# A change to a kernel

A Trainium2 kernel in raw Bass. Each change is traced through the code before it is run; then its result is given, and at the end why.

## The inputs

From the reference program:

~~~python
D_MODEL = 1024
BATCH = 1
SEQ = 256
DEPTH = 1
RET_HEADS = 4
RET_DK = 64
RET_DV = 128
RET_CHUNK = 128
RET_THETA = 10000.0
MOBA_HEADS = 8
MOBA_DH = 64
MOBA_BLOCK = 256
MOBA_TOPK = 3
MOBA_Q_CHUNK = 16
ROPE_THETA = 500000.0
ROPE_DIM = MOBA_DH // 4
RET_QK_W = RET_HEADS * RET_DK
RET_V_W = RET_HEADS * RET_DV
MOBA_W = MOBA_HEADS * MOBA_DH
D_MIX = RET_V_W + MOBA_W
D_IN = 2 * RET_QK_W + 2 * RET_V_W + 3 * MOBA_W
SPLITS = [int(v) for v in np.cumsum([RET_QK_W, RET_QK_W, RET_V_W, RET_V_W, MOBA_W, MOBA_W])]
N_EXPERTS = 32
TOP_K = 4
D_EXPERT = D_MODEL
SWIGLU_LIMIT = 7.0
SWIGLU_ALPHA = 1.702
MOE_BLOCK = 256
RMS_EPS = 1e-5
GN_EPS = 1e-6
NEG_INF = -1e30
kernel_name = "hybrid_retention_moba_moe_layer"
_drawn_inputs = setup_inputs
def setup_inputs(seed: int = 0) -> dict:
    key = jax.random.key(seed)
    ks = jax.random.split(key, 13)
    f32 = jnp.float32
    nrm = lambda k, shape, scale: jax.random.normal(k, shape, f32) * scale
    return {
        "x": nrm(ks[0], (BATCH, SEQ, D_MODEL), 1.0),
        "norm1_w": 1.0 + nrm(ks[1], (DEPTH, D_MODEL), 0.02),
        "w_in": nrm(ks[2], (DEPTH, D_MODEL, D_IN), D_MODEL ** -0.5),
        "ret_norm_w": 1.0 + nrm(ks[3], (DEPTH, RET_V_W), 0.02),
        "w_out": nrm(ks[4], (DEPTH, D_MIX, D_MODEL), D_MIX ** -0.5),
        "norm2_w": 1.0 + nrm(ks[5], (DEPTH, D_MODEL), 0.02),
        "w_router": nrm(ks[6], (DEPTH, D_MODEL, N_EXPERTS), D_MODEL ** -0.5),
        "b_router": nrm(ks[7], (DEPTH, N_EXPERTS), 0.01),
        "w1": nrm(ks[8], (DEPTH, N_EXPERTS, D_MODEL, 2 * D_EXPERT), D_MODEL ** -0.5),
        "b1": nrm(ks[9], (DEPTH, N_EXPERTS, 2 * D_EXPERT), 0.01),
        "w2": nrm(ks[10], (DEPTH, N_EXPERTS, D_EXPERT, D_MODEL), D_EXPERT ** -0.5),
        "b2": nrm(ks[11], (DEPTH, N_EXPERTS, D_MODEL), 0.01),
        "final_norm_w": 1.0 + nrm(ks[12], (D_MODEL,), 0.02),
    }
def setup_inputs(seed=0):
    import zlib
    import numpy as np
    out = dict(_drawn_inputs(seed))
    spreads = {}
    factors = {'b1': 8.0, 'b2': 8.0, 'final_norm_w': 2.884}
    for name, (base, spread) in spreads.items():
        noise = np.random.default_rng([zlib.crc32(name.encode()), seed]).standard_normal(out[name].shape)
        drawn = base * np.exp(spread * noise) if base else spread * noise
        out[name] = jnp.asarray(drawn.astype(out[name].dtype))
    for name, factor in factors.items():
        out[name] = (out[name] * factor).astype(out[name].dtype)
    return out
~~~

## The kernel

This version passes the check below. Parts that the changes do not touch are left out, as marked.

~~~python
import concourse.bass as bass
from concourse import mybir
from contextlib import ExitStack
F32 = mybir.dt.float32
BF16 = mybir.dt.bfloat16
I32 = mybir.dt.int32
ALU = mybir.AluOpType
ACT = mybir.ActivationFunctionType
AX = mybir.AxisListType
P = 128
SEQ = 256
T = SEQ // P
D = 1024
C = D // P
RET_HEADS, RET_DK, RET_DV = 4, 64, 128
MOBA_HEADS, MOBA_DH, MOBA_ROPE = 8, 64, 16
D_IN = 3072
E = 32
TOPK = 4
F = 1024
SLOTS = 64
ROUNDS = SEQ // SLOTS
BANK = 512
LIMIT, ALPHA = 7.0, 1.702
RMS_EPS, GN_EPS = 1e-5, 1e-6
SLOTS_1M = 24
SLOT_COLS = 2048
PAIRS = SLOTS_1M // 2
WIN_COLS = SLOT_COLS // C
WIN_CHUNKS = D_IN // WIN_COLS
WOUT_CHUNKS = C // 2
HEAD_CHUNKS = WIN_CHUNKS + WOUT_CHUNKS
W1_CHUNKS = C // 2
W2_CHUNKS = C // 4
STEP_CHUNKS = W1_CHUNKS + W2_CHUNKS
ROUND_CHUNKS = E * STEP_CHUNKS
PEEL = 6
UNROLL = 12
ITERS = (E - PEEL - 2) // UNROLL
TURNS = UNROLL * STEP_CHUNKS // PAIRS
LAST = E - 1
BIAS_STEP, RESID_STEP, READ_STEP = 14, 20, 22
LAST_PARTS = [(0, 2), (2, 3), (3, 4)]
END_HALVES = [(LAST, W1_CHUNKS), (LAST, W1_CHUNKS + 1), (E, 0)]
assert PEEL + ITERS * UNROLL + 2 == E and TURNS * PAIRS == UNROLL * STEP_CHUNKS
SENTINEL = 3.0e38
LT_BANK, LOGIT_BANK = (3, 0), (2, 6)
TURN0_BANK = (5, 3)
CUTS = {0: (1024, 2048), 1: (2048,), 2: (2048,), 3: (2048,), 4: (1024, 2048), 5: (2048,), 6: (2048,), 7: (2048,), 8: (2048,),
        10: (2048,)}
SPLIT = [(PEEL, 0), (PEEL, 2)]
MOVED, AHEAD = 3, 3 + PAIRS
DEAL = 4
WARM_X, WARM_WIN = 26, 12
DGE_SCRATCH = 1024
RQ, RK, RV, RG, MQ, MK, MV = 0, 256, 512, 1024, 1536, 2048, 2560
CHUNK_COL = [MQ, MK, MQ + 256, MK + 256, MV, MV + 256, RQ, RK, RV, RV + 256, RG, RG + 256]
FIRST_ORDER = [0, 1, 2, 3, 4, 5, 10, 11, 6, 8, 9, 7]
WOUT_ORDER = [2, 3, 0, 1]
KEPT_PARTS = [("ident", P), ("slot", 2 * SLOTS), ("row", E)]
HEAD_PARTS = [("before", P), ("causal", P), ("decay", RET_HEADS * SEQ), ("ret_cos", T * RET_DK), ("ret_sin", T * RET_DK),
              ("moba_cos", T * MOBA_ROPE), ("moba_sin", T * MOBA_ROPE)]
KEPT_COLS = sum(n for _, n in KEPT_PARTS)
HEAD_COLS = sum(n for _, n in HEAD_PARTS)
LATE_PARTS = [("wr", C * E), ("logits", T * (E + TOPK)), ("marked", T * (E + TOPK)), ("expl", T * E), ("brb", E)]
def col(e):
    return slice(e, e + 1) if isinstance(e, int) else bass.ds(e, 1)
def half_cols(half):
    return slice(half * BANK, (half + 1) * BANK)
def local_expert(i, j):
    return i * UNROLL + j
def step_chunks(j):
    return W1_CHUNKS if j == 0 else W2_CHUNKS if j == E else STEP_CHUNKS
def down_chunk(j, k):
    return k if j == E else k - W1_CHUNKS
def place_in_stream(j, k):
    return k if j == 0 else j * STEP_CHUNKS - W2_CHUNKS + k
def pair_of(j, k):
    return place_in_stream(j, k) % PAIRS
def doubled(j, k):
    return PEEL <= j < PEEL + UNROLL
def turned_half(w, half):
    return w.rearrange("p (i h s) -> p h i s", h=2, s=4)[:, half, :, :]
def cut_count(g, n):
    return sum(len(cuts) for at, cuts in CUTS.items() if at < g) + n + 1
def pair_count(r, i, j, k):
    g = place_in_stream(j, k)
    per_round = len(range(g % PAIRS, ROUND_CHUNKS - 1, PAIRS))
    if g % PAIRS in {pair_of(j, k) for j in (PEEL, PEEL + 1) for k in range(1, STEP_CHUNKS, 2)}:
        in_loop = ITERS * TURNS
        return 16 * (r * (per_round - in_loop) + (g // PAIRS + 1) - (in_loop if j >= PEEL + UNROLL else 0))
    return 16 * (r * per_round + i * TURNS + (g // PAIRS + 1))
def layer_kernel(nc, x, norm1_w, w_in, ret_norm_w, w_out, norm2_w, w_router, b_router,
# ... lines 94 to 98 left out
    w1_v = w1.rearrange("l e (q p s) n -> (l e) q p (s n)", p=P, s=DEAL)
    w2_v = w2.rearrange("l e (p s) n -> (l e) p (s n)", p=P)
    ctx = ExitStack()
    with ctx:
# ... lines 103 to 107 left out
        PS = ctx.enter_context(nc.psum_tensor("PS", [P, 8 * BANK], F32))
        def bank(b, n=1):
            return PS[:, b * BANK:(b + n) * BANK]
# ... lines 111 to 121 left out
        n2w = sb("n2w", [P, C])
# ... lines 123 to 132 left out
        c_at, at = {}, 0
        for name, n in KEPT_PARTS:
            c_at[name] = cst[:, at:at + n]
            at += n
        at = 0
        for name, n in HEAD_PARTS:
            c_at[name] = head_cst[:, at:at + n]
            at += n
        at = 0
        for name, n in LATE_PARTS:
            c_at[name] = late[:, at:at + n]
            at += n
        ident, before, causal = (c_at[n] for n in ("ident", "before", "causal"))
# ... lines 146 to 152 left out
        resid_v = resid[:, :, :].rearrange("p t (q i s) -> p t q s i", q=C // DEAL, s=DEAL)
        def x_cols(t, c):
            return resid_v[:, t, c // DEAL, c % DEAL, :]
# ... lines 156 to 176 left out
        gh = work[:, 0:512].rearrange("p (c s) -> p c s", c=C)
# ... lines 178 to 190 left out
        gx = g_sb
# ... lines 192 to 206 left out
        split_in = {at: sem(f"split_in{at[0]}_{at[1]}") for at in SPLIT}
# ... lines 208 to 280 left out
        rows0a_ready = sem("rows0a_ready")
        rows0b_ready = sem("rows0b_ready")
        gather0_done = sem("gather0_done")
# ... lines 284 to 288 left out
        gh0_ready = sem("gh0_ready")
        gh_ready = sem("gh_ready")
# ... lines 291 to 304 left out
        def read_most(eng, at, r, i, j):
            if isinstance(r, int) and local_expert(i, j) == READ_STEP:
                eng.wait_ge(most_ready, 1)
                read[at] = eng.value_load(most_i[0:1, 0:1], min_val=0, max_val=SEQ)
# ... lines 309 to 328 left out
        def _(sp):
            def load_win(j, c0, c1, done):
                dst = ring[:, j, :].rearrange("p (c n) -> p c n", c=C)
                cols = slice(CHUNK_COL[j], CHUNK_COL[j] + WIN_COLS)
                sp.dma_start(dst[:, c0:c1, :], win_v[:, c0:c1, cols]).then_inc(done, 16)
# ... lines 334 to 347 left out
            for q in range(C // DEAL):
                sp.dma_start(n2w[:, DEAL * q:DEAL * (q + 1)], norm2_w[0, DEAL * q * P:DEAL * (q + 1) * P]
                             .rearrange("(p s) -> p s", s=DEAL)).then_inc(small_in, 16)
            sp.dma_start(retw, ret_norm_w.broadcast_to([P, 512])).then_inc(retw_in, 16)
            sp.dma_start(brb, b_router.broadcast_to([P, E])).then_inc(small_in, 16)
            sp.dma_start(wr.rearrange("p (q s) n -> p q (s n)", s=DEAL),
                         w_router.rearrange("l (q p s) n -> p (l q) (s n)", p=P, s=DEAL)).then_inc(small_in, 16)
# ... lines 355 to 364 left out
                e, d = local_expert(i, j), pair_of(j, k)
                dst = ring[:, 2 * d:2 * d + 2, :].rearrange("p a n -> p (a n)")
                if j == E and k == W2_CHUNKS - 1:
                    for part, (a, b) in enumerate(LAST_PARTS):
                        sp.dma_start(dst[:, a * D:b * D], w2_half(e - 1, k)[:, a * D:b * D]).then_inc(last_in[part], 16)
                elif (j, k) in END_HALVES:
                    src = w2_half(e - 1, down_chunk(j, k))
                    sp.dma_start(dst[:, 0:2 * D], src[:, 0:2 * D]).then_inc(half_in[END_HALVES.index((j, k))], 16)
                    sp.dma_start(dst[:, 2 * D:], src[:, 2 * D:]).then_inc(pair_full[d], 16)
                elif j < E and k < W1_CHUNKS:
                    sp.dma_start(dst, w1_half(e, k)).then_inc(pair_full[d], 16)
                else:
                    sp.dma_start(dst, w2_half(e - 1, down_chunk(j, k))).then_inc(pair_full[d], 16)
            for g in FIRST_ORDER:
                if g == 10:
                    sp.wait_ge(decayed_ready, RET_HEADS)
                    sp.wait_ge(chunk_used, WIN_CHUNKS)
                elif g == 11:
                    sp.wait_ge(probT_ready, MOBA_HEADS)
                    sp.wait_ge(pv_done, 4)
                    sp.wait_ge(ret_done, RET_HEADS)
                    for v in range(2):
                        sp.dma_start(b1_sb[v * E:(v + 1) * E, :], b1[0, :, v * F:(v + 1) * F]).then_inc(late_in, 16)
                    sp.dma_start(b2_sb, b2[0, :, :]).then_inc(late_in, 16)
                    sp.wait_ge(gated, T)
                elif g == 8:
                    sp.wait_ge(retT_done, 2)
                elif g == 9:
                    sp.wait_ge(retT_done, 2)
                    sp.wait_ge(chunk_used, HEAD_CHUNKS - 2)
                else:
                    sp.wait_ge(chunk_used, min(2 * g + 2, HEAD_CHUNKS))
                if g == MOVED:
                    d = pair_of(0, g)
                    sp.dma_start(ring[:, 2 * d, :], w1_half(0, g)[:, 0:SLOT_COLS]).then_inc(pair_full[d], 16)
                    sp.dma_start(ring[:, 2 * d + 1, :], w2_half(1, 1)[:, SLOT_COLS:]).then_inc(ahead_in, 16)
                elif g < W1_CHUNKS:
                    load(0, 0, 0, g)
                else:
                    load(0, 0, 1 + (g - W1_CHUNKS) // STEP_CHUNKS, (g - W1_CHUNKS) % STEP_CHUNKS)
            moved_src = w1_half(0, MOVED)[:, SLOT_COLS:]
# ... lines 406 to 412 stand in the diff
                d = pair_of(j, k)
                sp.dma_start(ring[:, 2 * d, :], w2_half(j - 1, down_chunk(j, k))[:, 0:SLOT_COLS]).then_inc(pair_full[d], 16)
            def load_cut(j, k, freed):
                e, d = local_expert(0, j), pair_of(j, k)
                src = w1_half(e, k) if k < W1_CHUNKS else w2_half(e - 1, down_chunk(j, k))
                dst = ring[:, 2 * d:2 * d + 2, :].rearrange("p a n -> p (a n)")
                at = 0
                for n, cut in enumerate(CUTS[freed]):
                    sp.wait_ge(early_used, cut_count(freed, n))
                    sp.dma_start(dst[:, at:cut], src[:, at:cut]).then_inc(early_in[freed], 16)
                    at = cut
                sp.wait_ge(chunk_used, HEAD_CHUNKS + freed + 1)
                sp.dma_start(dst[:, at:], src[:, at:]).then_inc(pair_full[d], 16)
            def step_loads(r, i, j):
                for k in range(step_chunks(j)):
                    g = place_in_stream(j, k)
                    if isinstance(r, int) and i == 0 and (j, k - k % 2) in SPLIT:
                        sp.wait_ge(chunk_used, HEAD_CHUNKS + g - PAIRS + 1)
                        dst = ring[:, 2 * pair_of(j, k):2 * pair_of(j, k) + 2, :].rearrange("p a n -> p (a n)")
                        done = pair_full[pair_of(j, k - 1)] if k % 2 else split_in[(j, k)]
                        sp.dma_start(dst, w1_half(local_expert(i, j), k)).then_inc(done, 16)
                        continue
                    if doubled(j, k):
                        if k % 2:
                            sp.wait_ge(chunk_used, r * ROUND_CHUNKS + i * (UNROLL * STEP_CHUNKS)
                                       + (HEAD_CHUNKS + g - PAIRS + 1))
                            load_two(i, j, k - 1)
                        continue
                    if isinstance(r, int) and g == AHEAD:
                        load_ahead_rest(j, k)
                        continue
                    if isinstance(r, int) and g - PAIRS in CUTS:
                        load_cut(j, k, g - PAIRS)
                        continue
                    if g < PAIRS:
                        if isinstance(r, int):
                            continue
                        sp.wait_ge(chunk_used, r * ROUND_CHUNKS + HEAD_CHUNKS)
                    else:
                        sp.wait_ge(chunk_used, r * ROUND_CHUNKS + i * (UNROLL * STEP_CHUNKS)
                                   + (HEAD_CHUNKS + g - PAIRS + 1))
# ... lines 454 to 457 left out
            with sp.If(most_v > SLOTS):
# ... lines 459 to 462 left out
            sp.dma_start(fnw, final_norm_w.rearrange("(a n) -> a n", a=1).broadcast_to([P, D])).then_inc(fnw_in, 16)
# ... lines 464 to 468 left out
        def _(act):
# ... lines 470 to 483 left out
            def take_proj(j):
                act.wait_ge(chunk_used, j + 1)
                c0 = CHUNK_COL[j]
                for t in range(T):
                    ins = nc.scalar.activation(nat[:, t, c0:c0 + WIN_COLS],
                                               bank(4 + j % 2)[:, t * WIN_COLS:(t + 1) * WIN_COLS], ACT.Copy,
# ... lines 490 to 496 left out
                                             bias=stat[:, 8 + 2 * (h % 2) + t:9 + 2 * (h % 2) + t],
                                             scale=MOBA_DH ** -0.5,
                                             accum_out=stat[:, 12 + 2 * (h % 2) + t:13 + 2 * (h % 2) + t]
                                             ).then_inc(exp_ready, 1)
            act.wait_ge(rstd_ready, 1)
            for j in range(6):
                take_proj(j)
            exps(0)
            take_proj(6)
            exps(1)
            take_proj(7)
            exps(2)
            take_proj(8)
            exps(3)
            take_proj(9)
            take_proj(10)
            take_proj(11)
            act.wait_ge(nat_ready, WIN_CHUNKS)
            for t in range(T):
                nc.scalar.activation(gsig[:, t, :], nat[:, t, RG:RG + 512], ACT.Sigmoid).then_inc(siglu_ready, 1)
            act.wait_ge(gnvar_ready, 1)
            nc.scalar.activation(gn_rstd[:, :], gn_rstd[:, :], ACT.Sqrt).then_inc(gnstd_ready, 1)
            def square_x2(t, half, ready):
                act.wait_ge(x2_ready, ready)
                act.wait_ge(sumsq_ready, T + 2 * t + half)
                at = 36 + 2 * t + half
                nc.scalar.activation(dump, resid[:, t, half_cols(half)], ACT.Square, scale=1.0 / 32.0,
                                     accum_out=stat[:, at:at + 1]).then_inc(sumsq_ready, 1)
            def std_x2(t):
                act.wait_ge(var_ready, 2 + t)
                nc.scalar.activation(stat[:, 4 + t:5 + t], stat[:, 2 + t:3 + t], ACT.Sqrt).then_inc(std_ready, 1)
            square_x2(0, 0, 1)
            square_x2(0, 1, 1)
            std_x2(0)
            for b in range(2):
                act.wait_ge(h2T_done, b + 1)
                nc.scalar.activation(h2T[:, 0, 4 * b:4 * b + 4, :], bank(b).rearrange("p (c n) -> p c n", c=4),
                                     ACT.Copy).then_inc(h2T0_ready, 1)
            square_x2(1, 0, 2)
            act.wait_ge(h2T_done, 3)
            nc.scalar.activation(h2T[:, 1, 0:4, :], bank(6).rearrange("p (c n) -> p c n", c=4),
                                 ACT.Copy).then_inc(h2T1a_ready, 1)
# ... lines 539 to 545 stand in the diff
                                     bias=stat[:, 20 + t:21 + t]).then_inc(topexp_ready, 1)
            def take_rows(n):
                act.wait_ge(sig_ready, n)
                act.wait_ge(glin_ready, n)
                act.wait_ge(rows_done, n)
                nc.scalar.activation(gx, bank(4), ACT.Copy).then_inc(rows_ready, 1)
            act.wait_ge(rows_done, 1)
            nc.scalar.activation(gx1, bank(4), ACT.Copy).then_inc(rows_ready, 1)
            def expert_act(r, i, j):
                n = r * E + local_expert(i, j)
                read_most(act, "act", r, i, j)
                if j < E:
                    act.wait_ge(gate_ready, n + 1)
                    nc.scalar.activation(s_sb, g_sb, ACT.Sigmoid, scale=ALPHA).then_inc(sig_ready, 1)
                if j < LAST and not (isinstance(r, int) and j == 0):
                    take_rows(n + 1)
                if j == LAST:
                    act.wait_ge(actT_done, n + 1)
                    nc.scalar.activation(aT_last, bank(4).rearrange("p (c n) -> p c n", c=4), ACT.Copy
                                         ).then_inc(actT_ready, 1)
                    act.wait_ge(chunk_used, down_done(j, n))
                    nc.scalar.activation(y_sb, bank(5), ACT.Copy).then_inc(y_ready, 1)
                    return
                if j == E:
                    nc.scalar.activation(stat[:, 61:62], stat[:, 62:63], ACT.Sqrt)
                    act.wait_ge(chunk_used, down_done(j, n))
                    nc.scalar.activation(y_last, bank(1), ACT.Copy).then_inc(y_ready, 1)
                    return
                if j > 0:
                    act.wait_ge(chunk_used, down_done(j, n))
                    nc.scalar.activation(y_sb, bank(5), ACT.Copy).then_inc(y_ready, 1)
                if j < E:
                    act.wait_ge(actT_done, n + 1)
                    nc.scalar.activation(aT, bank(5).rearrange("p (c n) -> p c n", c=4), ACT.Copy
                                         ).then_inc(actT_ready, 1)
            run_experts(act, expert_act, 0)
            with act.If(read["act"] > SLOTS):
                with act.Fori(1, ROUNDS) as r:
                    take_rows(r * E)
                    run_experts(act, expert_act, r)
                act.wait_ge(combined, 4 * ROUNDS * E)
# ... lines 587 to 597 left out
            nc.scalar.activation(resid[:, 1, half_cols(0)], resid[:, 1, half_cols(0)], ACT.Copy,
# ... lines 599 to 602 left out
        def _(dve):
# ... lines 604 to 612 left out
            def w_cols(w, c0):
                return w[:, c0:c0 + 4].unsqueeze(2).broadcast_to([P, 4, P])
            dve.wait_ge(n1wT_done, 1)
            link(nc.vector.tensor_copy(n1w[:, :], bank(6)[:, 0:C]))
            for b in range(4):
                t, c0 = b // 2, 4 * (b % 2)
                dve.wait_ge(xT_done, b + 1)
                nc.vector.tensor_tensor(hT[:, t, c0:c0 + 4, :], bank(b).rearrange("p (c n) -> p c n", c=4),
                                        w_cols(n1w, c0), ALU.mult).then_inc(hT_ready, 1)
# ... lines 622 to 628 left out
            def rope(j):
# ... lines 630 to 637 left out
                for t in range(T):
                    v = nat[:, t, CHUNK_COL[j]:CHUNK_COL[j] + WIN_COLS].rearrange("p (h d) -> p h d", h=heads)
                    swapped = scr[:, 0:heads * dim].rearrange("p (h d) -> p h d", h=heads)
                    def table(tab, a, b):
                        return tab[:, t, a:b].unsqueeze(1).broadcast_to([P, heads, b - a])
# ... lines 643 to 654 left out
            def turn_qk(j, tile):
                dve.wait_ge(roped, j + 1)
                c0 = CHUNK_COL[j]
                for i in range(4):
                    for b in range(4):
                        src = nat[32 * i:32 * i + 32, :, c0:c0 + WIN_COLS].rearrange("p t (a b n) -> p t a b n", a=2, b=4)
# ... lines 661 to 663 left out
            def mask_max(g):
                for h in (2 * g, 2 * g + 1):
# ... lines 666 to 669 left out
                    nc.vector.tensor_tensor(pdiag, diag, causal.unsqueeze(1).broadcast_to([P, 2, P]), ALU.add)
# ... lines 671 to 761 left out
            dve.wait_ge(small_in, 16 * (C // DEAL + 3))
            nc.vector.tensor_tensor(wr, wr, n2w[:, :].unsqueeze(2).broadcast_to([P, C, E]),
                                    ALU.mult).then_inc(wr_ready, 1)
            def rms_var(t):
                dve.wait_ge(sumsq_ready, T + 2 * t + 2)
                at = 36 + 2 * t
                nc.vector.scalar_tensor_tensor(stat[:, 2 + t:3 + t], stat[:, at:at + 1], RMS_EPS, stat[:, at + 1:at + 2],
# ... lines 769 to 775 left out
            def make_bsel0():
                nc.vector.tensor_copy(bsel0, row_id[0:2 * E, 0:1].broadcast_to([2 * E, SLOTS])
                                      ).then_inc(bsel_ready, 1)
            def make_bsel(e):
                nc.vector.tensor_copy(bsel, row_id[0:2 * E, col(e)].broadcast_to([2 * E, SLOTS])
# ... lines 781 to 805 left out
            x2_cols = resid[:, 1, half_cols(1)].rearrange("p (i s) -> p i s", s=DEAL)
            sum_cols = bank(7).rearrange("p (i s) -> p i s", s=DEAL)
# ... lines 808 to 818 left out
            def make_pick_tile(e, t):
                return nc.vector.tensor_scalar(pick[:, t, :], slot_id[:, 0:SLOTS], place[:, t, col(e)],
# ... lines 821 to 843 left out
            def take_gather(n):
                dve.wait_ge(gather_done, n)
                rows = gh1 if isinstance(n, int) and n == 1 else gh
                nc.vector.tensor_tensor(rows.rearrange("p (h c) s -> p h c s", h=2),
                                        bank(4).rearrange("p (c h s) -> p h c s", c=4, h=2),
                                        n2w[:, :].rearrange("p (h c) -> p h c", h=2).unsqueeze(3)
                                        .broadcast_to([P, 2, 4, SLOTS]), ALU.mult).then_inc(gh_ready, 1)
# ... lines 851 to 856 left out
            def expert_dve(r, i, j):
                e = local_expert(i, j)
                n = r * E + e
                if j == E:
                    return
                read_most(dve, "dve", r, i, j)
                first = isinstance(r, int) and j == 0
                second = isinstance(r, int) and j == 1
                third = isinstance(r, int) and j == 2
                if not third:
                    make_pickg(e)
                if j < LAST and not first:
                    dve.wait_ge(bias_done, n + 1)
                    make_bsel(e + 1)
                    dve.wait_ge(rows_done, n)
                    make_pick(e + 1)
                if third:
                    take_put(n)
                    make_pickg(e)
                if second:
                    dve.wait_ge(gatesT_done, 1)
                    nc.vector.tensor_copy(gatesT, bank(7)[0:E, 0:SEQ]).then_inc(gatesT_ready, 1)
                dve.wait_ge(chunk_used, up_done(j, n))
                gate_bank, lin_bank = (bank(2), bank(3)) if second else (bank(0), bank(1))
                nc.vector.tensor_scalar(g_sb, gate_bank, LIMIT, None, ALU.min).then_inc(gate_ready, 1)
                nc.vector.tensor_scalar(a_sb, lin_bank, LIMIT, -LIMIT, ALU.min, ALU.max).then_inc(lin_ready, 1)
                dve.wait_ge(gate_ready, n + 1)
                dve.wait_ge(lin_ready, n + 1)
                nc.vector.scalar_tensor_tensor(a_sb, a_sb, 1.0, g_sb, ALU.add, ALU.mult).then_inc(glin_ready, 1)
                dve.wait_ge(glin_ready, n + 1)
                dve.wait_ge(sig_ready, n + 1)
                nc.vector.tensor_tensor(a_sb, a_sb, s_sb, ALU.mult).then_inc(act_ready, 1)
                if j == LAST:
                    take_last_put(n + 1)
                    return
                if not first:
                    take_gather(n + 1)
                if not second:
                    take_put(n + 1)
            def softmax(t):
                dve.wait_ge(topexp_ready, t + 1)
                link(nc.vector.scalar_tensor_tensor(gates[:, t, 0:E], marked[:, t, 0:E], SENTINEL, expl[:, t, :],
                                                    ALU.is_equal, ALU.mult))
# ... lines 900 to 915 stand in the diff
            softmax(0)
            softmax(1)
            link(nc.vector.reduce_max(most[:, :], bank(2)[:, T * E:(T + 1) * E], AX.X))
            nc.vector.tensor_copy(most_i[:, :], most[0:1, :]).then_inc(most_ready, 1)
            take_gather(1)
            run_experts(dve, expert_dve, 0)
            with dve.If(read["dve"] > SLOTS):
                with dve.Fori(1, ROUNDS) as r:
                    dve.wait_ge(pick_ready, r * E)
                    dve.wait_ge(pickg_ready, r * E)
                    nc.vector.tensor_scalar(place[:, :, :], place[:, :, :], -float(SLOTS), None,
                                            ALU.add).then_inc(place_ready, 1)
                    dve.wait_ge(place_ready, r)
                    dve.wait_ge(bias_done, r * E)
                    make_pick(0)
                    make_bsel(0)
                    take_gather(r * E)
                    run_experts(dve, expert_dve, r)
                dve.wait_ge(combined, 4 * ROUNDS * E)
            def final_reciprocal(t):
                dve.wait_ge(std_ready, 4 + t)
                nc.vector.reciprocal(stat[:, 6 + t:7 + t], stat[:, 4 + t:5 + t]).then_inc(rstd_ready, 1)
                dve.wait_ge(rstd_ready, 2 + t)
            dve.wait_ge(pick_ready, E)
            dve.wait_ge(fnw_in, 16)
            dve.wait_ge(combined, 4 * E - 1)
            nc.vector.tensor_tensor(resid[:, 1, half_cols(0)], bank(6), fnw[:, half_cols(0)],
                                    ALU.mult).then_inc(fnw_mixed, 1)
            final_reciprocal(0)
            for half in range(2):
                cols = half_cols(half)
                nc.vector.scalar_tensor_tensor(resid[:, 0, cols], bank(2 + half), stat[:, 6:7], fnw[:, cols],
                                               ALU.mult, ALU.mult).then_inc(out_ready, 1)
            final_reciprocal(1)
            nc.vector.scalar_tensor_tensor(resid[:, 1, half_cols(1)], bank(7), stat[:, 7:8], fnw[:, half_cols(1)],
                                           ALU.mult, ALU.mult).then_inc(out_ready, 1)
        @block.tensor
        def _(pe):
            mm = nc.tensor.matmul
            def keep_warm(times):
                for _ in range(times):
# ... lines 957 to 960 left out
            def transpose_x(t, half):
                pe.wait_ge(x_in[half if t == 0 else 2], 16)
                for c in range(4):
                    cols = slice((4 * half + c) * P, (4 * half + c + 1) * P)
                    last = nc.tensor.transpose(bank(2 * t + half)[:, c * P:(c + 1) * P], resid[:, t, cols], ident)
# ... lines 966 to 971 left out
            def project_part(j, t, c0, c1):
                w = ring[:, j, :].rearrange("p (c n) -> p c n", c=C)
                for c in range(c0, c1):
# ... lines 975 to 1004 left out
            def scores(g):
                pair = (2 * g, 2 * g + 1)
                rows = [slice(0, 64), slice(64, 128)]
                if g:
                    pe.wait_ge(masked, 2 * g)
                for h in pair:
                    q, k = qkT[rows[h % 2], 4 + h // 2, :], qkT[rows[h % 2], 8 + h // 2, :]
                    mm(bank(h % 2)[:, 0:P], q[:, 0:P], k[:, 0:P], start=True, stop=True)
                for h in pair:
                    q, k = qkT[rows[h % 2], 4 + h // 2, :], qkT[rows[h % 2], 8 + h // 2, :]
# ... lines 1015 to 1022 left out
            def prob_v(g):
# ... lines 1024 to 1027 left out
                for a, b, key, block, first, end in ((0, P, 0, 0, True, True), (P, SEQ, 0, 1, True, False),
                                                     (P, SEQ, 1, 2, False, True)):
                    for h in (2 * g, 2 * g + 1):
                        v = nat[:, key, MV + h * MOBA_DH:MV + (h + 1) * MOBA_DH]
                        last = mm(bank(3)[64 * (h % 2):64 * (h % 2) + 64, a:b], v,
                                  probT[:, h % 2, block * P:(block + 1) * P], start=first, stop=end)
# ... lines 1034 to 1044 left out
            def ret_v(h):
                pe.wait_ge(decayed_ready, h + 1)
                cols = slice(h * RET_DV, (h + 1) * RET_DV)
                v = nat[:, :, RV + h * RET_DV:RV + (h + 1) * RET_DV]
                mm(bank(0)[:, cols], decayed[:, h % 2, 0:P], v[:, 0, :], start=True, stop=True)
                mm(bank(1)[:, cols], decayed[:, h % 2, P:2 * P], v[:, 0, :], start=True, stop=False)
                mm(bank(1)[:, cols], decayed[:, h % 2, 2 * P:3 * P], v[:, 1, :], start=False,
# ... lines 1052 to 1090 left out
            def transpose_ret():
                pe.wait_ge(nat_ready, WIN_CHUNKS)
                pe.wait_ge(ret_ready, T)
                for i in range(2):
                    for a in range(2):
                        for t in range(T):
                            cols = (2 * i + a) * P
                            last = nc.tensor.transpose(bank(4 + i)[:, a * SEQ + t * P:a * SEQ + (t + 1) * P],
                                                       ret[:, t, cols:cols + P], ident)
                    last.then_inc(retT_done, 1)
            pe.wait_ge(pv_taken, 4)
            for s, pair in enumerate(WOUT_ORDER[0:2]):
                pe.wait_ge(head_full[WIN_CHUNKS + s], 16)
                for c in (2 * pair, 2 * pair + 1):
                    for t in range(T):
                        if s == 1 and c % 2 == 1 and t == 1:
                            transpose_ret()
                        last = wout(s, c, t)
                        if s == 0 and c % 2 == 0 and t == 0:
                            ret_v(2)
                            ret_v(3)
                last.then_inc(chunk_used, 1)
            pe.wait_ge(retT_ready, 2)
            for s in (2, 3):
                pe.wait_ge(head_full[WIN_CHUNKS + s], 16)
            last_c = [(s, c) for s in (2, 3) for c in (2 * WOUT_ORDER[s], 2 * WOUT_ORDER[s] + 1)]
            for s, c in last_c:
                last = wout(s, c, 0)
            last.then_inc(wout_done, 1)
            def bias(n, sel=bsel, b0=0, start=True):
                pe.wait_ge(bsel_ready, n + 1)
                for half in range(2):
                    for v in range(2):
                        last = mm(bank(b0 + v)[64 * half:64 * half + 64, :], sel[v * E:(v + 1) * E, :],
                                  turned_half(b1_sb[v * E:(v + 1) * E, :], half), start=start, stop=False)
                last.then_inc(bias_done, 1)
            def transpose_x2(t, out, c0, c1, ready):
                pe.wait_ge(x2_ready, ready)
                for c in range(c0, c1):
                    last = nc.tensor.transpose(out[:, (c - c0) * P:(c - c0 + 1) * P], x_cols(t, c), ident)
                last.then_inc(h2T_done, 1)
            def logits_part(t, c0, c1):
                for c in range(c0, c1):
                    g = c % 4
                    last = mm(bank(LT_BANK[t])[g * E:(g + 1) * E, 0:P], wr[:, c, :], h2T[:, t, c, :],
                              start=(c < 4), stop=(c >= 4))
                return last
            def turn_logits(t):
                pe.wait_ge(lT_ready, t + 1)
                mm(bank(LOGIT_BANK[t])[:, 0:E], lT[:, t, :], row_id, start=True, stop=True).then_inc(logits_done, 1)
# ... lines 1141 to 1150 stand in the diff
            for s, c in last_c[0:3]:
                wout_col(s, c, 1, 0)
            for b in range(2):
                transpose_x2(0, bank(b), 4 * b, 4 * b + 4, 1)
            s, c = last_c[3]
            wout_col(s, c, 1, 0).then_inc(wout_half_done, 1)
            s, c = last_c[0]
            wout_col(s, c, 1, 1)
            pe.wait_ge(wr_ready, 1)
            pe.wait_ge(h2T0_ready, 2)
            logits_part(0, 0, 8).then_inc(lT_done, 1)
            s, c = last_c[1]
            wout_col(s, c, 1, 1).then_inc(chunk_used, 1)
            turn_logits(0)
            for s, c in last_c[2:4]:
                last = wout_col(s, c, 1, 1)
            last.then_inc(chunk_used, 1)
            transpose_x2(1, bank(6), 0, 4, 2)
            pe.wait_ge(member_ready, 1)
            mm(bank(2)[:, 0:E], before_w[:, :], member[:, 0, :], start=True, stop=True).then_inc(prefix0_done, 1)
            transpose_x2(1, bank(4), 4, 6, 3)
            transpose_x2(1, bank(5), 6, 8, 4)
            pe.wait_ge(h2T1a_ready, 1)
            logits_part(1, 0, 4)
            pe.wait_ge(h2T1b_ready, 1)
            logits_part(1, 4, 6)
            pe.wait_ge(h2T1b_ready, 2)
            logits_part(1, 6, 8).then_inc(lT_done, 1)
            turn_logits(1)
            pe.wait_ge(pick0_ready, 1)
            for half in range(2):
                gather0_rows(0, half)
            pe.wait_ge(member_ready, T)
            mm(bank(2)[:, E:2 * E], ones_w[:, :], member[:, 0, :], start=True, stop=False)
            mm(bank(2)[:, E:2 * E], before_w[:, :], member[:, 1, :], start=False, stop=True)
            mm(bank(2)[:, 2 * E:3 * E], ones_w[:, :], member[:, 0, :], start=True, stop=False)
            mm(bank(2)[:, 2 * E:3 * E], ones_w[:, :], member[:, 1, :], start=False, stop=True).then_inc(prefix_done, 1)
            pe.wait_ge(late_in, 48)
            bias(0, bsel0)
# ... lines 1190 to 1197 stand in the diff
                pe.wait_ge(pickg_ready, n)
                for t in range(T):
                    last = nc.tensor.transpose(out[:, t * P:(t + 1) * P], pickg[:, t, :], ident)
                last.then_inc(put_done, 1)
            def gather_rows(n):
                pe.wait_ge(pick_ready, n + 1)
                for t in range(T):
                    for half in range(2):
                        last = mm(bank(4)[64 * half:64 * half + 64, :], pick[:, t, :], resid[:, t, half_cols(half)],
                                  start=(t == 0), stop=(t == T - 1))
                last.then_inc(rows_done, 1)
            def turn_rows(n):
                pe.wait_ge(rows_ready, n)
                rows = gx1 if isinstance(n, int) and n == 1 else gx
                gx_v = rows.rearrange("p (i s) -> p s i", s=DEAL)
                for c in range(4):
                    last = nc.tensor.transpose(bank(4)[:, c * P:(c + 1) * P], gx_v[:, c, :], ident)
                last.then_inc(gather_done, 1)
            def combine(put, y, tiles, start=False, halves=(0, 1)):
                for t in tiles:
                    for half in halves:
                        rows = slice(64 * half, 64 * half + 64)
                        last = mm(bank(2 + 4 * t + half), put[rows, t * P:(t + 1) * P], y[rows, :],
                                  start=start, stop=False, skip_group_check=True)
                        last.then_inc(combined, 1)
            def wait_early(r, g):
                if isinstance(r, int) and g - PAIRS in CUTS and g != AHEAD:
                    pe.wait_ge(early_in[g - PAIRS], 16 * len(CUTS[g - PAIRS]))
            def up(r, i, j, first):
                second = isinstance(r, int) and j == 1
                third = isinstance(r, int) and j == 2
                rows, b0 = (gh1, 2) if second else (gh, 0)
                if second:
                    pe.wait_ge(most_ready, 1)
                for q in range(W1_CHUNKS):
                    d = pair_of(j, q)
                    if isinstance(r, int) and i == 0 and (j, q - q % 2) in SPLIT:
                        if q % 2:
                            pe.wait_ge(pair_full[pair_of(j, q - 1)], pair_count(r, i, j, q - 1))
                        else:
                            pe.wait_ge(split_in[(j, q)], 16)
                    elif not (doubled(j, q) and q % 2):
# ... lines 1240 to 1245 stand in the diff
                        moved = first and q == MOVED and c % 2 == 1
                        if moved:
                            pe.wait_ge(moved_in, 16)
                            pe.wait_ge(moved_end_in, 16)
                        w = moved_w if moved else ring[:, 2 * d + c % 2, :]
                        for v in range(2):
                            for half in range(2):
                                at = v * F + half * BANK
                                last = mm(bank(b0 + v)[64 * half:64 * half + 64, :], rows[:, c, :], turned_half(w[:, v * F:(v + 1) * F], half),
                                          start=(second and c == 0), stop=(c == C - 1))
                                if isinstance(r, int) and (c % 2) * SLOT_COLS + at + BANK in CUTS.get(g, ()):
                                    last.then_inc(early_used, 1)
                        if first and c == C - 2:
                            turn_rows(1)
                    last.then_inc(chunk_used, 1)
                    if first and q == 2:
                        gather_rows(1)
                    if second and q == 0:
                        turn_act(0, bank(5))
                    if second and q == 1:
                        put_transposes(1, bank(4))
                    if second and q == 2:
                        transpose_gates()
                        bias(1, bsel, 2, False)
                    if third and q == 2:
                        pe.wait_ge(gatesT_ready, 1)
                        combine(putb, y_sb, (0, 1), True)
                        put_transposes(2, bank(4))
            def down_part(j, k, c0, c1, aT_n, out):
                d, h = pair_of(j, k), down_chunk(j, k)
                for c in range(c0, c1):
                    for half in range(2):
                        cols = (c % 2) * D + half * BANK
                        last = mm(out[64 * half:64 * half + 64, :], aT_n[:, c, 64 * h:64 * h + 64],
                                  ring[:, 2 * d + c // 2, cols:cols + BANK],
                                  start=(h == 0 and c == 0), stop=(h == 1 and c == 3))
                return last
            def down(r, i, j, k):
                if not (doubled(j, k) and k % 2):
                    pe.wait_ge(pair_full[pair_of(j, k)], pair_count(r, i, j, k))
                g = place_in_stream(j, k)
# ... lines 1287 to 1308 left out
            def last_step(r, i):
                n = r * E + LAST
                pe.wait_ge(gh_ready, n + 1)
# ... lines 1312 to 1320 left out
            def end_step(r, i):
# ... lines 1322 to 1327 left out
                for part, (c0, c1) in enumerate(LAST_PARTS):
                    pe.wait_ge(last_in[part], 16 * (r + 1))
                    last = down_part(E, 1, c0, c1, aT_last, bank(1))
# ... lines 1331 to 1337 left out
            def second_rest(r, i, j, n):
# ... lines 1339 to 1348 left out
                pe.wait_ge(gh_ready, n + 2)
            def expert_pe(r, i, j):
# ... lines 1351 to 1355 left out
                first = isinstance(r, int) and j == 0
                if first:
                    pe.wait_ge(gh0_ready, n + 1)
                    return up(r, i, j, first)
                pe.wait_ge(gh_ready, n + 1)
                up(r, i, j, first)
# ... lines 1362 to 1383 left out
                pe.wait_ge(gh_ready, n + 2)
# ... lines 1385 to 1402 left out
            with pe.If(read["pe"] > SLOTS):
# ... lines 1404 to 1411 left out
def constants():
# ... lines 1413 to 1423 left out
    part["slot"] = np.tile(np.arange(1, SLOTS + 1), (P, 2))
    part["row"] = p[:, None] % E == np.arange(E)[None, :]
    for name, dim, theta in (("ret", RET_DK, 10000.0), ("moba", MOBA_ROPE, 500000.0)):
        half = dim // 2
# ... lines 1428 to 1449 left out
~~~

## The check

Each version is built for the chip and then run in the instruction-level simulator with its race detector on. The run must end, and the outputs must be finite and agree with the reference within bounds. A version can fail by a data race, a semaphore race, a deadlock, NaN or inf, wrong values, a read of memory that it has not written, or a refusal by the build. The simulator fills memory that was never written with NaN and refuses most reads of bytes that still belong to an earlier tile.

## Change 1, to the kernel above

~~~diff
--- before.py
+++ after.py
@@ -406,7 +406,7 @@
             sp.wait_ge(logits_done, T)
             sp.wait_ge(chunk_used, HEAD_CHUNKS)
             sp.dma_start(moved_w[:, BANK:], moved_src[:, BANK:]).then_inc(moved_in, 16)
-            sp.wait_ge(gather0_done, 2)
+            sp.wait_ge(gather0_done, 3)
             sp.dma_start(moved_w[:, 0:BANK], moved_src[:, 0:BANK]).then_inc(moved_end_in, 16)
             def load_ahead_rest(j, k):
                 sp.wait_ge(early_used, cut_count(MOVED, 0))
@@ -539,7 +539,9 @@
             square_x2(1, 1, 4)
             std_x2(1)
             act.wait_ge(rows0_done, 1)
-            nc.scalar.activation(gx[0:64, :], bank(4)[0:64, :], ACT.Copy).then_inc(rows0a_ready, 1)
+            gx_deal, rows_deal = (v.rearrange("p (i s) -> p i s", s=DEAL) for v in (gx[0:64, :], bank(4)[0:64, :]))
+            for a in (0, 2):
+                nc.scalar.activation(gx_deal[:, :, a:a + 2], rows_deal[:, :, a:a + 2], ACT.Copy).then_inc(rows0a_ready, 1)
             for t in range(T):
                 act.wait_ge(top_ready, t + 1)
                 nc.scalar.activation(expl[:, t, :], logits[:, t, 0:E], ACT.Exp,
@@ -900,16 +902,19 @@
                 link(nc.vector.reduce_sum(stat[:, 24 + t:25 + t], gates[:, t, 0:E], AX.X))
                 link(nc.vector.reciprocal(stat[:, 26 + t:27 + t], stat[:, 24 + t:25 + t]))
                 link(nc.vector.tensor_scalar(gates[:, t, 0:E], gates[:, t, 0:E], stat[:, 26 + t:27 + t], None, ALU.mult))
-            def take_gather0(half):
-                dve.wait_ge(gather0_done, half + 1)
-                return nc.vector.tensor_tensor(gh[:, 4 * half:4 * half + 4, :],
-                                               bank(TURN0_BANK[half])[:, 0:4 * SLOTS].rearrange("p (c s) -> p c s", c=4),
-                                               n2w[:, 4 * half:4 * half + 4].unsqueeze(2).broadcast_to([P, 4, SLOTS]),
+            def take_gather0(half, c0, c1, done):
+                dve.wait_ge(gather0_done, done)
+                at = 4 * half
+                return nc.vector.tensor_tensor(gh[:, at + c0:at + c1, :],
+                                               bank(TURN0_BANK[half])[:, c0 * SLOTS:c1 * SLOTS]
+                                               .rearrange("p (c s) -> p c s", c=c1 - c0),
+                                               n2w[:, at + c0:at + c1].unsqueeze(2).broadcast_to([P, c1 - c0, SLOTS]),
                                                ALU.mult)
             dve.wait_ge(rows0_done, 2)
             nc.vector.tensor_copy(gx[64:P, :], bank(4)[64:P, :]).then_inc(rows0b_ready, 1)
-            take_gather0(0).then_inc(gh0_ready, 1)
-            take_gather0(1).then_inc(gh_ready, 1)
+            take_gather0(0, 0, 2, 1).then_inc(gh0_ready, 1)
+            take_gather0(0, 2, 4, 2).then_inc(gh0_ready, 1)
+            take_gather0(1, 0, 4, 3).then_inc(gh_ready, 1)
             dve.wait_ge(bias_done, 1)
             make_bsel(1)
             make_pick(1)
@@ -1141,10 +1146,10 @@
             def gather0_rows(t, half):
                 return mm(bank(4)[64 * half:64 * half + 64, :], pick[:, t, :], resid[:, t, half_cols(half)],
                           start=(t == 0), stop=(t == T - 1))
-            def turn_rows0(half):
+            def turn_rows0(half, cols=range(4)):
                 rows = slice(64 * half, 64 * half + 64)
                 gx_v = gx.rearrange("p (i s) -> p s i", s=DEAL)
-                for c in range(4):
+                for c in cols:
                     last = nc.tensor.transpose(bank(TURN0_BANK[half])[:, c * SLOTS:(c + 1) * SLOTS], gx_v[rows, c, :],
                                                ident[rows, rows])
                 last.then_inc(gather0_done, 1)
@@ -1190,8 +1195,9 @@
             pe.wait_ge(pick_ready, 1)
             for half in range(2):
                 gather0_rows(1, half).then_inc(rows0_done, 1)
-            pe.wait_ge(rows0a_ready, 1)
-            turn_rows0(0)
+            for a in range(2):
+                pe.wait_ge(rows0a_ready, a + 1)
+                turn_rows0(0, (2 * a, 2 * a + 1))
             pe.wait_ge(rows0b_ready, 1)
             turn_rows0(1)
             def put_transposes(n, out):
@@ -1240,6 +1246,8 @@
                         pe.wait_ge(pair_full[d], pair_count(r, i, j, q))
                     g = place_in_stream(j, q)
                     wait_early(r, g)
+                    if first and q == 1:
+                        pe.wait_ge(gh0_ready, 2)
                     if first and q == W1_CHUNKS // 2:
                         pe.wait_ge(gh_ready, 1)
                     for c in (2 * q, 2 * q + 1):
~~~

### Trace

**Step 1. The hunks in order.**
- SP: the wait before loading `moved_w[:, 0:BANK]` goes from `gather0_done` 2 to 3.
- ACT: one copy of `bank(4)[0:64, :]` into `gx[0:64, :]` becomes two copies, deal indices 0..1 and then 2..3. Each increments `rows0a_ready`.
- DVE: `take_gather0` gets `c0, c1, done`. Half 0 is taken in two instructions, each incrementing `gh0_ready`. Half 1 now waits for `gather0_done` 3.
- PE helper: `turn_rows0` takes a column list. Bank is `TURN0_BANK[half]`, 5 or 3.
- PE body: half 0 is turned as (0, 1) after `rows0a_ready` 1, and as (2, 3) after `rows0a_ready` 2.
- PE `up`: the first expert waits for `gh0_ready` 2 at q == 1.

**Step 2. The split copy: are shapes and bytes right?**
`gx[0:64, :]` has 512 fp32 columns, because `bank(4)` has 512. The view `"p (i s) -> p i s"` with s=4 is [64, 128, 4]. Each slice is [64, 128, 2], with column 4i+s. Trip a=0 writes s=0, 1 and trip a=2 writes s=2, 3, so the four slices cover all 512 columns once. ScalarE may read PSUM and write SBUF, and the dtype is fp32 with element-aligned starts. The transpose reads `gx_v[rows, c, :]`, where `gx_v` is `"p (i s) -> p s i"`, so c is s. Transposes 0 and 1 need only the first copy, and `rows0a_ready` 1 is attached to that copy. While they run, the second copy writes other words of the same rows, and no byte is shared.

**Step 3. ACT against PE in bank 4.**
Both copies read partitions 0..63 of bank 4. `gather0_rows(1, 1)` may still write partitions 64..127, which are other quadrants. The PSUM page says different quadrants of one bank may be accessed together. DVE's `tensor_copy(gx[64:P, :], bank(4)[64:P, :])` is also confined to the upper quadrants. The next PE write of bank 4 rows 0..63 is `gather_rows(1)` at q == 2. By then PE has passed `pe.wait_ge(rows0a_ready, a + 1)` with a=1, hence value 2, and `rows0b_ready` 1. Closed.

**Step 4. Counts of `gather0_done`.**
The increments are 1 after columns (0, 1), 2 after (2, 3), and 3 after half 1. All come from PE in program order, and matmuls complete in order. DVE waits for 1, 2 and 3. SP waits for 3, which means that every transpose has finished reading `gx`. That is the meaning the old value 2 had, whichever buffer `moved_w` overlays. No printed wait retains the old count.

**Step 5. `gh0_ready` and `gh`.**
DVE writes `gh[:, 0:2]` and raises it to 1, then writes `gh[:, 2:4]` and raises it to 2. `expert_pe` waits for `gh0_ready` n + 1 = 1. In `up`, q=0 uses c=0, 1. At q=1 the wait for 2 stands before c=2, 3, with c=3 the end of that pair. At q=2, `gh_ready` 1 stands before c=4, 5, and q=3 uses c=6, 7. In later rounds `first` is False, so neither wait recurs. The values match the reads.

**Step 6. Operands of the new DVE instructions.**
First: `bank(5)[:, 0:128]` as [128, 2, 64], `n2w[:, 0:2]` broadcast to [128, 2, 64], output `gh[:, 0:2, :]`. Second: `bank(5)[:, 128:256]`, `n2w[:, 2:4]`, `gh[:, 2:4, :]`. Third: `bank(3)[:, 0:256]`, `n2w[:, 4:8]`, `gh[:, 4:8, :]`. Each has one PSUM input and one SBUF input, which is legal. `n2w` was waited for earlier by `dve.wait_ge(small_in, 16 * (C // DEAL + 3))`. The factors per chunk are unchanged, so the values stay those of the reference.

**Step 7. Can it deadlock?**
ACT needs only `rows0_done` 1 for both copies. PE then needs `rows0a_ready` 1 and 2, and then `rows0b_ready` 1. DVE's rows0b copy comes before its gather waits and needs only `rows0_done` 2, which PE raised already. `gather0_done` 1 needs nothing from DVE's take. No cycle appears.

**Step 8. What does PE do while DVE reads bank 5?**
The old `turn_rows0(0)` issued four transposes into `bank(5)[:, 0:256]` and then one increment, so DVE read bank 5 only after the last of those writes. PE then went to bank 3, since `TURN0_BANK = (5, 3)`.

Now PE writes columns 0..127 of bank 5 and raises `gather0_done` to 1. It waits for `rows0a_ready` 2, which comes from ACT, and writes `bank(5)[:, 128:256]`. Meanwhile DVE passes `dve.wait_ge(gather0_done, 1)` and reads `bank(5)[:, 0:128]`.

Is there an edge from that DVE read to the second pair of transposes? The read increments `gh0_ready`. PE's first waits for it are in `expert_pe` and in `up`, both after all the turns. PE's own wait before columns 2, 3 is on ACT, and ACT's second copy waits for nothing from DVE. In the other direction, DVE waits only for 1, not 2. Neither access is ordered before the other.

**Step 9. Are the two accesses in conflict, given disjoint columns?**
The transposes take [64, 128] input and give outputs of 128 partitions by 64 columns, so they touch all four quadrants of bank 5. The DVE read also spans 128 partitions. The Trainium skill's page "PSUM — Partial Sum Buffer" says that a TensorE write and a VectorE read on one bank × quadrant raise a collision even at disjoint columns, and it asks for guarding by bank rather than address. The quadrant separation that closed step 3 is absent here.

**Step 10. Can they meet in time?**
ACT's two copies handle 256 elements per partition each. DVE's upper-half copy handles 512 and starts when `rows0_done` is 2, slightly after ACT's first. By the VectorE page's PSUM formula DVE's copy is near (120 + 512)/0.96, about 660 ns. By its ScalarE formula, ACT's two are near 2 × (172 + 256)/1.2, about 710 ns, less some overlap. So DVE's first take and PE's second pair of transposes fall close together. Whatever the exact timing, the lack of order is plain from the semaphores.

**Step 11. Remaining uses of bank 5.**
Its earlier contents, `transpose_x2(1, bank(5), 6, 8, 4)`, are freed before reuse by `pe.wait_ge(h2T1b_ready, 2)`. DVE's second read waits for 2, after both turn groups, and then PE moves on to bank 3. The only exposed pair is DVE's first take against turns 2 and 3.

**Step 12. Weighing.**
Chunk mapping, counts, operands and progress all hold, so wrong values, a hang and a refusal are unlikely. The fault expected first is an unordered TensorE write and VectorE read in PSUM bank 5, on disjoint columns but the same quadrants. The remaining doubt is whether the detector judges by bank or by bytes. By bytes, the version would pass. The forecast is a PSUM bank conflict.

Verdict before the run: it fails with a data race (chance of passing: 20 in 100).

### Result

The version failed with a data race.

~~~text
PsumBankConflict: PSUM bank conflict (core 0): DVE READ(PS) and the earlier PE WRITE(PS) both use PSUM bank 5, partitions 0-31, and nothing orders them: the earlier instruction is PE instruction #430 and engine DVE is only synchronized with PE instructions through #428.
Prior Instruction I-4249 :  PE Matmult out=[dt.float32@PS_set+2752:[[4096, 128], [1, 64]]] in=[dt.float32@cst_set:[[288, 64], [1, 64]], dt.float32@work_set+1283:[[4352, 64], [4, 128]]] start_tensor_calc=True stop_tensor_calc=True is_transpose=True tile_size=(64, 128) tile_position=(0, 0)  update:S[gather0_done]++1
Current Instruction I-2192 : DVE TensorTensor wait:S[gather0_done]>=1 out=[dt.float32@work_set:[[4352, 128], [1, 128]]] in=[dt.float32@PS_set+2560:[[4096, 128], [1, 128]], dt.float32@n2w_set:[[8, 128], [1, 2], [0, 64]]] op=AluOpType.mult  update:S[gh0_ready]++1
~~~

## Trying a fix

Steps 8 and 9 found it: DVE I-2192, waiting for `gather0_done` 1, reads PSUM bank 5 (`PS_set+2560`); PE #430, the c = 3 transpose (`+2752`), wrote it, while DVE knows PE only through #428. PE's second pair needs an edge from DVE's first take.

~~~diff
--- before.py
+++ after.py
@@ -1198,4 +1198,6 @@
             for a in range(2):
                 pe.wait_ge(rows0a_ready, a + 1)
+                if a:
+                    pe.wait_ge(gh0_ready, 1)
                 turn_rows0(0, (2 * a, 2 * a + 1))
             pe.wait_ge(rows0b_ready, 1)
~~~

`gh0_ready` 1 is raised by DVE's read of bank 5, so both later transposes follow it. That take needs only `gather0_done` 1 and earlier work, so no cycle forms. `gh0_ready` 2 follows `gather0_done` 2, hence PE's new wait. Half 1 stays in bank 3. The interleaved columns of `gx` are disjoint bytes. What remains is a hidden conflict in left-out lines, which seems unlikely. Chance of passing: 91 in 100.

The patched version passed the check.

The run confirms that the added wait removes the bank 5 conflict and lets nothing else show; the patched version was not run on a chip. The patch cures the fault by order, though PE's second pair of transposes can no longer overlap DVE's first take. ACT's second copy still can. Giving the second pair a bank of its own would keep the overlap of those transposes with the take, if a bank is free, which depends on left-out lines.

## Why change 1 failed

PSUM accesses by two engines need order by bank × quadrant, not by address: the Trainium skill's "PSUM — Partial Sum Buffer". Before the change, `gather0_done` rose only after all four transposes, and PE then moved to bank 3.

A run on a chip could go wrong when the two overlap: that page measured `PSUM_COLLISION` and wrong reads even at disjoint columns. The failing version was not run on a chip.

The trace in hindsight. Step 8 decided it, by following `gather0_done` 1 to DVE and finding that PE's second pair waits only on ACT. Step 9 supplied the bank × quadrant rule, and step 3 had applied the same rule correctly to the split by partitions in bank 4. The finding does not rest on the timing in step 10. The result settles step 12's doubt: the checker judges by bank and partitions, not by bytes, since columns 192 to 255 conflict with a read of 0 to 127. Step 11 named no second exposed pair on bank 5, and none showed in the patched version.

To carry over. When one completion increment is split so that a reader on another engine starts on part of a PSUM bank, check whether the producer's remaining writes go to that bank in the same quadrants with nothing that orders them against the read; disjoint columns do not separate them.
